# A change to a kernel

A Trainium2 kernel in raw Bass. Each change is traced through the code before it is run; then its result is given, and at the end why.

## The inputs

From the reference program:

~~~python
D_MODEL = 1024
BATCH = 1
SEQ = 256
DEPTH = 2
GRID_W = 64
CTX_LEN = 256
HEAD_DIM = 64
ROPE_BASE = 10000.0
NORM_EPS = 1e-6
GN_EPS = 1e-5
NEG_INF = -1e30
NA_HEADS = D_MODEL // HEAD_DIM // 2
NA_ROWS = 8
NA_COLS = 16
RET_HEADS = D_MODEL // HEAD_DIM // 2
RET_CHUNK = 128
W_A = NA_HEADS * HEAD_DIM
W_B = RET_HEADS * HEAD_DIM
AB_SPLITS = (W_A, 2 * W_A, 3 * W_A, 3 * W_A + W_B, 3 * W_A + 2 * W_B, 3 * W_A + 3 * W_B)
AB_IN = 3 * W_A + 4 * W_B
AB_OUT = W_A + W_B
SWA_Q_HEADS = D_MODEL // HEAD_DIM
SWA_KV_HEADS = 4
SWA_WINDOW = 128
SWA_Q_W = SWA_Q_HEADS * HEAD_DIM
SWA_KV_W = SWA_KV_HEADS * HEAD_DIM
SWA_IN = SWA_Q_W + 2 * SWA_KV_W
SWA_OUT = SWA_Q_W
PEER_HEADS = 8
PEER_KEYS = 128
PEER_EXPERTS = PEER_KEYS * PEER_KEYS
PEER_TOPK = 16
PEER_QDIM = 256
PEER_BLOCK = 128
kernel_name = 'hybrid_na_retention_swa_peer'
_drawn_inputs = setup_inputs
def setup_inputs(seed: int = 0) -> dict:
    key = jax.random.key(seed)
    ks = jax.random.split(key, 24)
    f32 = jnp.float32
    n_even = (DEPTH + 1) // 2
    n_odd = DEPTH // 2
    nrm = lambda k, shape, s: jax.random.normal(k, shape, f32) * s
    base_decay = jnp.log(-jnp.log1p(-jnp.power(2.0, -5.0 - jnp.arange(RET_HEADS, dtype=f32))))
    return {
        'x': nrm(ks[0], (BATCH, SEQ, D_MODEL), 1.0),
        'c': nrm(ks[1], (BATCH, D_MODEL), 1.0),
        'ctx': nrm(ks[2], (BATCH, CTX_LEN, D_MODEL), 1.0),
        'c_ctx': nrm(ks[3], (D_MODEL,), 1.0),
        'mod_w': nrm(ks[4], (DEPTH, D_MODEL, 6 * D_MODEL), D_MODEL ** -0.5),
        'mod_b': nrm(ks[5], (DEPTH, 6 * D_MODEL), 0.02),
        'norm1_g': 1.0 + nrm(ks[6], (DEPTH, D_MODEL), 0.02),
        'norm2_g': 1.0 + nrm(ks[7], (DEPTH, D_MODEL), 0.02),
        'ab_w_in': nrm(ks[8], (n_even, D_MODEL, AB_IN), D_MODEL ** -0.5),
        'ab_w_out': nrm(ks[9], (n_even, AB_OUT, D_MODEL), AB_OUT ** -0.5),
        'na_q_norm': 1.0 + nrm(ks[10], (n_even, HEAD_DIM), 0.02),
        'na_k_norm': 1.0 + nrm(ks[11], (n_even, HEAD_DIM), 0.02),
        'na_rpb': nrm(ks[12], (n_even, NA_HEADS, 2 * NA_ROWS - 1, 2 * NA_COLS - 1), 0.1),
        'ret_log_decay': base_decay[None, None, :] + nrm(ks[13], (n_even, 2, RET_HEADS), 0.05),
        'swa_w_in': nrm(ks[14], (n_odd, D_MODEL, SWA_IN), D_MODEL ** -0.5),
        'swa_w_out': nrm(ks[15], (n_odd, SWA_OUT, D_MODEL), SWA_OUT ** -0.5),
        'swa_q_norm': 1.0 + nrm(ks[16], (n_odd, HEAD_DIM), 0.02),
        'swa_k_norm': 1.0 + nrm(ks[17], (n_odd, HEAD_DIM), 0.02),
        'swa_sink': nrm(ks[18], (n_odd, SWA_Q_HEADS), 0.5),
        'peer_w_q': nrm(ks[19], (DEPTH, D_MODEL, PEER_HEADS * PEER_QDIM), D_MODEL ** -0.5),
        'peer_sub_keys': nrm(ks[20], (DEPTH, PEER_HEADS, 2, PEER_KEYS, PEER_QDIM // 2), (PEER_QDIM // 2) ** -0.5),
        'peer_u': nrm(ks[21], (DEPTH, PEER_EXPERTS, D_MODEL), D_MODEL ** -0.5),
        'peer_v': nrm(ks[22], (DEPTH, PEER_EXPERTS, D_MODEL), 0.5),
    }
def setup_inputs(seed=0):
    import zlib
    import numpy as np
    out = dict(_drawn_inputs(seed))
    spreads = {}
    factors = {'na_q_norm': 5.492,
     'na_k_norm': 4.765,
     'na_rpb': 3.386,
     'swa_q_norm': 8.0,
     'swa_k_norm': 8.0,
     'swa_sink': 8.0}
    for name, (base, spread) in spreads.items():
        noise = np.random.default_rng([zlib.crc32(name.encode()), seed]).standard_normal(out[name].shape)
        drawn = base * np.exp(spread * noise) if base else spread * noise
        out[name] = __import__('jax').numpy.asarray(drawn.astype(out[name].dtype))
    for name, factor in factors.items():
        out[name] = (out[name] * factor).astype(out[name].dtype)
    return out
~~~

## The kernel

This version passes the check below. Parts that the changes do not touch are left out, as marked.

~~~python
from contextlib import ExitStack
import numpy as np
import concourse.bass as bass
from concourse import mybir
ALU = mybir.AluOpType
ACT = mybir.ActivationFunctionType
AX = mybir.AxisListType.X
F32 = mybir.dt.float32
U32 = mybir.dt.uint32
P = 128
D = 1024
KC = D // P
TOK = 256
NT = 2 * TOK // P
HD = 64
# ... lines 16 to 18 left out
NEG = -1e30
LOWEST = -3.4e38
HEADS0 = 8
HEADS1, KV1 = 16, 4
BLK = 512
NW = 3
PH = 8
TOPK = 16
NU = 6
NV = 6
# ... lines 29 to 34 stand in the diff
T_IOTA = T_DIST + 2 * TOK
T_PERM = T_IOTA + TOPK
T_SUM4 = T_PERM + P
T_MASK = T_SUM4 + 2
T_END = T_MASK + 7 * P
def constant_table():
# ... lines 41 to 46 left out
    rope = np.concatenate([np.cos(ang), -np.sin(ang), np.sin(ang)], axis=1)
    t[:, T_ROPE:T_DIST] = rope.reshape(2, P, 96).transpose(1, 0, 2).reshape(P, 192)
# ... lines 49 to 56 stand in the diff
    t[8 * (n // 32) + 32 * (n // 8 % 4) + n % 8, T_PERM + n] = 1.0
    return t
# ... lines 59 to 71 left out
    total, at, out = sum(costs), 0.0, []
# ... lines 73 to 76 left out
def backbone(nc, a, out):
    with ExitStack() as ctx:
        def sb(name, shape, dt=F32):
            return ctx.enter_context(nc.sbuf_tensor(name, shape, dt))
        def sem(name):
            return ctx.enter_context(nc.semaphore(name))
        PASS = [(0, [2, 3]), (0, [0, 1]), (1, [0]), (1, [1])]
        NORM = [(0, [2, 3]), (0, [0, 1]), (1, [2, 3]), (1, [0]), (1, [1])]
        KIND0 = ["q", "k", "v", "rq", "rk", "rv", "gate"]
        UNITS, U_OF = [], []
        for l, tl in NORM:
            a0 = len(UNITS)
            if l == 0:
# ... lines 90 to 106 stand in the diff
        RET = [0, HEADS0, 3 * HEADS0]
        RMS = {k: n for n, k in enumerate([("n1", 0), ("n2", 0), ("n1", 1), ("n2", 1), ("n1", 2), ("n1", 3),
                                           ("n1", 4), ("n2", 2), ("n2", 3)])}
        ROW = {k: n for n, k in enumerate([(p, w) for p in range(4) for w in ("g1", "g2", "A2", "sh2")
                                           if (p, w) != (3, "g2")])}
        VEC = {"g1": 2, "sh2": 3, "A2": 4, "g2": 5}
        X = sb("resid", [P, NT, D])
        W = sb("wring", [P, NW, 2048])
        G2 = sb("g2_rows", [P, 2, D])
        TB = sb("table", [P, T_MASK])
        VC = sb("vec_cols", [P, P])
        MC = [sb(f"mod_cols{l}", [P, 48, 2]) for l in range(2)]
        SC = sb("silu_c", [P, KC, 32])
        gains = sb("gains", [P, 4, HD])
        LG = sb("log_gamma", [P, 4, 16])
# ... lines 122 to 127 stand in the diff
        TOPI = sb("top_idx", [P, 3, 16, TOPK], U32)
        IDX = sb("idx", [P, NR, TOPK], U32)
        BEST = sb("best", [P, NR, TOPK])
        EXPS = sb("exps", [P, NR, TOPK])
        EZ = sb("exp_sum", [P, 3, NR])
# ... lines 133 to 141 left out
        H2 = sb("h2", [P, 3, D])
        AR = sb("arena", [P, 18432])
        PS = ctx.enter_context(nc.psum_tensor("ps", [P, 8, 512], F32))
        ident = TB[:, T_ID:T_ID + P]
        perm = TB[:, T_PERM:T_SUM4]
        def view(a0, n, pattern, **k):
            return AR[:, a0:a0 + n].rearrange(pattern, **k)
        QA = view(0, 2048, "p (w c n) -> p w c n", w=2, c=4)
        KA = view(2048, 4096, "p (w c n) -> p w c n", w=2, c=4)
        VA = view(6144, 4096, "p (w t n) -> p w t n", w=2, t=NT)
        SK = view(0, 2048, "p (h n) -> p h n", h=16)
        K1T = view(2048, 2048, "p (c n) -> p c n", c=4)
        V1 = view(4096, 1024, "p (t n) -> p t n", t=NT)
        MASK = AR[:, 5120:5120 + 7 * P]
        Q1T = view(6144, 2048, "p (t c n) -> p t c n", t=2, c=8)
        O = view(10240, 2048, "p (t n) -> p t n", t=2)
        XN = O
        HT = view(12288, 2048, "p (k n) -> p k n", k=KC)
        M0 = 14336
# ... lines 161 to 163 left out
        PB = view(M0, 1024, "p (b n) -> p b n", b=2)
        PT = view(M0 + 1024, 1024, "p (b k n) -> p b k n", b=2, k=4)
        NB = view(M0 + 2048, 2048, "p (b t n) -> p b t n", b=2, t=2)
        ST = view(M0, 2048, "p (b w n) -> p b w n", b=2, w=2)
# ... lines 168 to 176 stand in the diff
            return PS[:, 6 if l == 0 and b >= 4 else b % 2, :]
        def MT(l):
            return PS[:, 7 if l == 0 else 5, :]
        QTB = view(M0, 512, "p (b n) -> p b n", b=2)
        ld_tab, ld_x, ld_row, ld_g = sem("ld_tab"), sem("ld_x"), sem("ld_row"), sem("ld_g")
        setup_t, setup_sc, sc_zero, dv = sem("setup_t"), sem("setup_sc"), sem("sc_zero"), sem("dve_chain")
        ld_mask = sem("ld_mask")
# ... lines 184 to 186 left out
        row_mm, row_ev = sem("row_mm"), sem("row_ev")
        n_ms, n_rt, n_rs = sem("n_ms"), sem("n_rt"), sem("n_rs")
        n1_xn, n1_tr, n1_ev = sem("n1_xn"), sem("n1_tr"), sem("n1_ev")
        pr_half, pr_mm, pr_free, pr_sq, pr_ms = sem("pr_half"), sem("pr_mm"), sem("pr_free"), sem("pr_sq"), sem("pr_ms")
# ... lines 191 to 196 stand in the diff
        op_tr, op_ev, op_half, op_mm, op_x = sem("op_tr"), sem("op_ev"), sem("op_half"), sem("op_mm"), sem("op_x")
        sk_in, n2_h, n2_tr, n2_ev = sem("sk_in"), sem("n2_h"), sem("n2_tr"), sem("n2_ev")
        pq_mm, pq_ev, ps_mm, tp_done = sem("pq_mm"), sem("pq_ev"), sem("ps_mm"), sem("tp_done")
# ... lines 200 to 204 left out
        v_used, tile_added, st_out = sem("v_used"), sem("tile_added"), sem("st_out")
        blocks = []
        def group(kind, l, n, b, split, freed):
            for half in range(2):
                blocks.append(((kind, n, b, half), kind, l, b, split, half, freed[half]))
        for n in range(4):
            group("mod", 0, 0, n, "K", [(mod_mm, 2 * n + 1), (mod_mm, 2 * n + 2)])
        def in_groups(j):
# ... lines 213 to 219 stand in the diff
                group("out", PASS[p][0], p, b, "K", [(op_half, o0 + nt * (b + 1)), (op_mm, o0 + nt * (b + 1))])
# ... lines 221 to 228 left out
        for n in range(12):
            group("mod", 1, 1, n, "K", [(mod_mm, 24 + 2 * n + 1), (mod_mm, 24 + 2 * n + 2)])
# ... lines 231 to 236 stand in the diff
            n = place[key]
            eng.wait_ge(w_in[n % NW], 16 * (n // NW + 1))
            return W[:, n % NW, :]
        def c_norm(j):
            return [2.0] + [0.5 * len(NORM[j][1])] * 4
# ... lines 242 to 249 stand in the diff
        def c_out(p):
            nt = len(PASS[p][1])
            return [1.8] + [0.5] * (2 * nt) + [6.8] * (2 * nt)
        def c_prep(p):
            nt = len(PASS[p][1])
            return [1.8] * 3 + [2.5] + [0.5] * (4 * nt) + [1.95 * nt] * 16 + [0.5]
        def table_of(*parts):
            out = {}
            for costs, first, last in parts:
                for s in spread(costs, first, last):
                    out[s] = out.get(s, 0) + 1
# ... lines 261 to 272 stand in the diff
                yield from s
# ... lines 274 to 283 left out
        def steps_at(T0, slot, steps):
            for _ in range(BESIDE[T0].get(slot, 0)):
                next(steps)
# ... lines 287 to 344 left out
        def _(pe):
            def turn(dst, src, n=P):
                return nc.tensor.transpose(dst, src, ident[0:n, 0:n])
            def ada(l, blocks_of_ada):
                for b in blocks_of_ada:
                    if l == 0 and b >= 5:
                        pe.wait_ge(mod_row, b)
                    for half in range(2):
                        w = w_wait(pe, ("mod", l, b, half)).rearrange("p (k n) -> p k n", n=512)
                        for q in range(4):
                            mm = nc.tensor.matmul(MP(l, b)[32 * q:32 * q + 32, :], SC[:, 4 * half + q, :], w[:, q, :],
                                                  start=half == 0, stop=half == 1, skip_group_check=True)
                        mm.then_inc(mod_mm, 1)
                        if half == 0 and b > blocks_of_ada[0]:
                            mod_turn(l, b - 1)
                        yield
                mod_turn(l, blocks_of_ada[-1])
                yield
# ... lines 363 to 371 left out
            def row(p, which):
                l, tl = PASS[p]
                c, v, n = tl[0] // 2, VEC[which], ROW[p, which]
                pe.wait_ge(mc_done, l + 2)
                if n:
                    pe.wait_ge(row_ev, n)
                for k in range(KC):
                    mm = nc.tensor.matmul(PS[:, 4 + k // 4, (k % 4) * P:(k % 4 + 1) * P],
                                          MC[l][:, v * KC + k, c:c + 1].broadcast_to([P, P]), ident, start=True, stop=True)
                mm.then_inc(row_mm, 1)
            def norm1(j):
                yield
                tl = NORM[j][1]
                nt = len(tl)
# ... lines 386 to 391 stand in the diff
                        pe.wait_ge(n1_ev, u - 1)
                    for kk in range(2):
                        for e in range(nt):
                            mm = turn(PS[:, 2 + m % 2, (kk * nt + e) * P:(kk * nt + e + 1) * P],
                                      XN[:, tl[e] % 2, (2 * m + kk) * P:(2 * m + kk + 1) * P])
                    mm.then_inc(n1_tr, 1)
# ... lines 398 to 407 stand in the diff
                        if u >= 3:
                            pe.wait_ge(pr_free, u - 2)
# ... lines 410 to 416 left out
                    if m >= u0 and UNITS[m][3] in TURNED:
                        n = turned[m]
                        pe.wait_ge(pr_qn, n + 1)
                        if n >= 2:
                            pe.wait_ge(pr_ev, n - 1)
                        for c in range(4):
# ... lines 423 to 471 stand in the diff
                        for c, kt in enumerate(kts):
                            val = VA[:, 0, kt, h * HD:(h + 1) * HD] if l == 0 else V1[:, kt, (h // 4) * HD:(h // 4 + 1) * HD]
# ... lines 474 to 479 stand in the diff
                pe.wait_ge(at_o, I_OF[p][1])
                pe.wait_ge(at_exp, I_OF[p][1])
# ... lines 482 to 506 left out
            def outp(p):
                l, tl = PASS[p]
# ... lines 509 to 516 stand in the diff
                    if n >= 2:
# ... lines 518 to 523 left out
                for u in range(2 * nt):
# ... lines 525 to 527 left out
                    for half in range(2):
# ... lines 529 to 532 left out
                        mm.then_inc((op_half, op_mm)[half], 1)
                    yield
            def prep(p):
# ... lines 536 to 542 stand in the diff
                pe.wait_ge(op_x, 2 * (t0 + nt))
# ... lines 544 to 603 left out
            turn(PS[:, 7, 0:16], W[0:16, 2, P:2 * P], 16).then_inc(setup_t, 1)
            pe.wait_ge(setup_sc, 1)
            for _ in chain(ada(0, range(4)), norm1(0), proj(0), beside(chain(attn(0), ret(0)), ada(0, range(4, 12))), outp(0)):
# ... lines 607 to 617 stand in the diff
                act.dma_start(NB[:, h % 2, :, 0:TOK], a["nab"][h].rearrange("(t p) n -> p t n", p=P)).then_inc(nb_in[h % 2], 16)
            def root(which, n, tl):
                act.wait_ge(n_ms, RMS[which, n] + 1)
                lo, hi = tl[0], tl[-1] + 1
                nc.scalar.activation(st[:, 2, lo:hi], st[:, 1, lo:hi], ACT.Sqrt).then_inc(n_rt, 1)
            def ada(l, bs):
                for b in bs:
                    yield
                    act.wait_ge(mod_mm, 24 * l + 2 * b + 2)
                    if b >= 2:
                        act.wait_ge(mod_tr, 12 * l + b - 1)
                    nc.scalar.activation(MR(l, b), MP(l, b), ACT.Copy).then_inc(mod_row, 1)
                    yield
                yield
            def norm1(j):
                l, tl = NORM[j]
                root("n1", j, tl)
                act.wait_ge(n_rs, RMS["n1", j] + 1)
                for t in tl:
                    nc.scalar.activation(XN[:, t % 2, :], X[:, t, :], ACT.Copy, scale=st[:, 3, t:t + 1]).then_inc(n1_xn, 1)
                yield
                for m in range(4):
# ... lines 640 to 645 stand in the diff
                        wd = 256 if UNITS[u][3] == "kv" else 512
                        act.wait_ge(pr_mm, u + 1)
# ... lines 648 to 658 left out
                    if m >= u0 and UNITS[m][3] in TURNED:
# ... lines 660 to 663 left out
                        if l == 0:
# ... lines 665 to 700 stand in the diff
                act.wait_ge(lg_done, 1)
# ... lines 702 to 722 left out
            def outp(p):
                l, tl = PASS[p]
                nt, t0 = len(tl), T_OF[p]
                yield
                for n in range(2 * nt):
                    t, q = tl[n // 2], n % 2
                    act.wait_ge(op_tr, 2 * t0 + n + 1)
                    if n == 0 and p < 3:
                        act.dma_start(SK, a["subk"][l]).then_inc(sk_in, 16)
                    nc.scalar.activation(HT[:, 4 * q:4 * q + 4, (t % 2) * P:(t % 2 + 1) * P],
                                         PS[:, 2 + n % 2, :].rearrange("p (c n) -> p c n", c=4), ACT.Copy).then_inc(op_ev, 1)
                    yield
                for u in range(2 * nt):
                    yield
# ... lines 737 to 777 left out
            def gathers(T0, T1_, steps):
                exps(8 * T0)
                exps(8 * T0 + 1)
                for slot in range(S1 * T0, S1 * T1_ + LAG):
                    if slot % TOPK == 0 and S1 * T0 < slot <= S1 * T1_:
# ... lines 783 to 789 stand in the diff
                    if slot % TOPK == 4 and 8 * T0 + 2 <= g < 8 * T1_:
                        exps(g)
                assert next(steps, "end") == "end"
# ... lines 793 to 802 left out
            nc.scalar.activation(LG[:, 0, :], LG[:, 3, :], ACT.Exp).then_inc(lg_e, 1)
            act.wait_ge(ld_x, 32)
            for _ in chain(ada(0, range(4)), norm1(0), proj(0), beside(chain(attn(0), ret(0)), ada(0, range(4, 12))), outp(0)):
# ... lines 806 to 816 stand in the diff
            def link(ins):
                count[0] += 1
                ins.then_inc(dv, 1)
                v.wait_ge(dv, count[0])
# ... lines 821 to 830 left out
            def row(dst, p, which):
                n = ROW[p, which]
                v.wait_ge(row_mm, n + 1)
                nc.vector.tensor_copy(dst, PS[:, 4:6, :].rearrange("p b n -> p (b n)")).then_inc(row_ev, 1)
# ... lines 835 to 846 left out
            def ada(l, bs):
                for _ in range(2 * len(bs)):
                    yield
                mod_cols(l, bs[0], bs[-1] + 1)
                yield
# ... lines 852 to 881 left out
            def heads(x):
                return x.rearrange("p (h d) -> p h d", d=HD)
# ... lines 884 to 894 left out
            def part_b(u):
# ... lines 896 to 941 left out
                for e in range(2):
                    if t < 2:
                        ins = nc.vector.tensor_tensor(q4[:, :, e, :], heads(T1[:, 0:256]), heads(T2[:, 0:256]), ALU.add)
                    else:
                        ins = nc.vector.tensor_copy(q4[:, :, e, :], heads(base))
# ... lines 947 to 967 stand in the diff
                            ins = nc.vector.tensor_reduce(neg_max, PS[:, i % 2, 0:nk], AX, ALU.max, negate=True)
                        else:
                            if i - 2 >= i0:
                                v.wait_ge(at_tr, i - 1)
                            if l == 0:
# ... lines 973 to 985 stand in the diff
                        nc.vector.tensor_copy(PT[:, m % 2, 0:nk // P, :], PS[:, 2 + m % 2, 0:nk].rearrange("p (k n) -> p k n", n=P))\
                          .then_inc(at_pT, 1)
                    if i - 2 >= i0:
# ... lines 989 to 1000 stand in the diff
                if n >= 1:
# ... lines 1002 to 1005 left out
            def ret(p):
# ... lines 1007 to 1039 left out
                for t in range(2):
                    oc = heads(OC[:, t, :])
                    link(nc.vector.tensor_tensor(oc, oc, gst[:, 3, t, :].unsqueeze(2).broadcast_to([P, 8, HD]), ALU.mult))
                    nc.vector.tensor_tensor(O[:, t, 512:1024], OC[:, t, :], O[:, t, 512:1024], ALU.mult).then_inc(rt_o, 1)
                v.wait_ge(rt_o, 2 * p + 2)
                yield
# ... lines 1046 to 1053 stand in the diff
                v.wait_ge(row_ev, ROW[p, "g1"] + 1)
                for u in range(2 * nt):
# ... lines 1056 to 1076 stand in the diff
                    v.wait_ge(u_dot, S1 * (t0 + nt - 3))
                rms("n2", p, tl, lambda t: H2[:, (t0 + tl.index(t)) % 3, :])
# ... lines 1079 to 1086 stand in the diff
                    yield
                for hp in range(17):
# ... lines 1089 to 1161 left out
            def add_tile(T):
# ... lines 1163 to 1170 left out
                ins.then_inc(tile_added, 1)
                v.wait_ge(tile_added, T + 1)
            def gathers(T0, T1_, steps):
# ... lines 1174 to 1180 stand in the diff
                        add_tile(slot // S1 - 1)
                    if slot >= S1 * T1_:
# ... lines 1183 to 1207 left out
            mod_cols(0, 0, 4)
            for _ in chain(n0, proj(0), beside(chain(attn(0), ret(0)), ada(0, range(4, 12))), outp(0)):
# ... lines 1210 to 1220 stand in the diff
def kernel(**inputs):
# ... lines 1222 to 1244 left out
~~~

## The check

Each version is built for the chip and then run in the instruction-level simulator with its race detector on. The run must end, and the outputs must be finite and agree with the reference within bounds. A version can fail by a data race, a semaphore race, a deadlock, NaN or inf, wrong values, a read of memory that it has not written, or a refusal by the build. The simulator fills memory that was never written with NaN and refuses most reads of bytes that still belong to an earlier tile. The race detector takes semaphore waits and drains, with what follows from them, as order. Queue order serves between TensorE's matmuls and transposes, except in the row-tile case below; on another engine it does not order a compute instruction's write after an earlier compute instruction's read, whatever the distance. It also counts as data races, when nothing orders them, two engines on one PSUM bank and 32-partition quadrant, reads included; two matmuls from different row tiles of one tiling mode into one bank and quadrant; and two Pool instructions in which different Q7 cores both read or both write the same 16 partitions, the cores being counted from each operand's start partition. A wait on an engine's compute instruction covers its earlier compute instructions. Most reads of SBUF or PSUM bytes last written under another tensor's name are refused, padding included.

## Change 1, to the kernel above

~~~diff
--- before.py
+++ after.py
@@ -29,6 +29,7 @@
 NR = 4
 PAIR = 2 * TOPK
 LAG = PAIR + 4
+ACT_AFTER, DVE_AFTER = 1, 2
 T_ID = 0
 T_ROPE = T_ID + P
 T_DIST = T_ROPE + 2 * 96
@@ -49,8 +50,8 @@
     i, j = np.arange(TOK)[None, :], np.arange(TOK)[:, None]
     t[:, T_DIST:T_DIST + 2 * TOK] = (i - j).reshape(2, P, TOK).transpose(1, 0, 2).reshape(P, 2 * TOK)
     out = np.abs(i - j) > WINDOW
-    t[:, T_MASK:T_MASK + P] = np.where(out, NEG, 0.0)[P:, :P]
-    t[:, T_MASK + 4 * P:T_MASK + 5 * P] = np.where(out, NEG, 0.0)[:P, P:]
+    t[:, T_MASK + 2 * P:T_MASK + 3 * P] = np.where(out, NEG, 0.0)[P:, :P]
+    t[:, T_MASK + 6 * P:T_END] = np.where(out, NEG, 0.0)[:P, P:]
     t[:, T_IOTA:T_PERM] = np.arange(TOPK)
     t[:, T_SUM4:T_MASK] = np.arange(P)[:, None] % 32 == np.arange(2)
     n = np.arange(P)
@@ -90,17 +91,24 @@
                 UNITS += [(0, g, t, k) for g, k in enumerate(KIND0) for t in tl]
             else:
                 UNITS += [(1, 2, t, "kv") for t in tl]
-                if tl[0] < 2:
-                    UNITS += [(1, g, t, "q") for g in range(2) for t in tl]
+                if tl[0] == 0:
+                    UNITS += [(1, g, 0, "q") for g in range(2)]
             U_OF.append((a0, len(UNITS)))
+        UNITS += [(1, g, 1, "q") for g in range(2)]
+        U_OF.append((U_OF[-1][1], len(UNITS)))
         NORMED, TURNED = ("q", "k", "kv"), ("q", "k", "kv", "rq", "rk")
         normed = [sum(u[3] in NORMED for u in UNITS[:n]) for n in range(len(UNITS) + 1)]
         turned = [sum(u[3] in TURNED for u in UNITS[:n]) for n in range(len(UNITS) + 1)]
         ITEMS, I_OF = [], []
-        for l, tl in PASS:
+        for l, heads_of, tl in ((0, HEADS0, [2, 3]), (0, HEADS0, [0, 1]), (1, HEADS1, [0]), (1, KV1, [0]), (1, HEADS1, [1])):
             a0 = len(ITEMS)
-            ITEMS += [(l, h, t) for h in range((HEADS0, HEADS1)[l]) for t in tl]
+            ITEMS += [(l, h, t) for h in range(heads_of) for t in tl]
             I_OF.append((a0, len(ITEMS)))
+        EARLY, LATE = 2, 3
+        LAST_I = [I_OF[n][1] for n in (0, 1, LATE, 4)]
+        J_OF = [0, 1, 3, 4, 5]
+        KEYS1 = [2, 3, 0, 1]
+        LATE_S = [(0, 1), (6, 7)]
         XN_OF = np.cumsum([0] + [len(tl) for _, tl in NORM]).tolist()
         T_OF = np.cumsum([0] + [len(tl) for _, tl in PASS]).tolist()
         TILE = [(l, t) for l, tl in PASS for t in tl]
@@ -122,6 +130,7 @@
         sink = sb("sink", [P, 2, HEADS1])
         st = sb("stats", [P, 4, NT])
         sums = sb("sums", [P, 3, 16])
+        late = sb("late_sums", [P, 4, 16])
         gst = sb("gn_stats", [P, 4, 2, 8])
         nst = sb("unit_stats", [P, 2, 3, 8])
         TOPV = sb("top_vals", [P, 3, 16, TOPK])
@@ -168,9 +177,10 @@
         DC = view(M0 + 2048, 1024, "p (w n) -> p w n", w=2)
         DT = view(M0 + 3072, 1024, "p (w n) -> p w n", w=2)
         OC = view(M0, 1024, "p (t n) -> p t n", t=2)
-        G1 = AR[:, M0:M0 + 1024]
+        G1 = [AR[:, M0:M0 + 1024] if p != 2 else AR[:, 8192:9216] for p in range(4)]
         YT = view(M0 + 1024, 1024, "p (b n) -> p b n", b=2)
-        ROWS2 = view(M0 + 2048, 2048, "p (w n) -> p w n", w=2)
+        A2 = [AR[:, M0 + 2048:M0 + 3072] if p != 2 else AR[:, 9216:10240] for p in range(4)]
+        SH2 = AR[:, M0 + 3072:M0 + 4096]
         def MR(l, b):
             return VB[:, b % 2, 0:512] if l == 0 else AR[:, M0 + 2048 + 512 * (b % 2):M0 + 2560 + 512 * (b % 2)]
         def MP(l, b):
@@ -191,6 +201,7 @@
         pr_rt, pr_qn, pr_tr, pr_ev, pr_gate = sem("pr_rt"), sem("pr_qn"), sem("pr_tr"), sem("pr_ev"), sem("pr_gate")
         at_s, at_max, at_exp, at_tr = sem("at_s"), sem("at_max"), sem("at_exp"), sem("at_tr")
         at_pT, at_pv, at_o = sem("at_pT"), sem("at_pv"), sem("at_o")
+        at_d, at_a = sem("at_d"), sem("at_a")
         nb_in = [sem(f"nb_in{i}") for i in range(2)]
         rt_arg, rt_exp, rt_dc, rt_s = sem("rt_arg"), sem("rt_exp"), sem("rt_dc"), sem("rt_s")
         rt_m, rt_pv, rt_var, rt_sd, rt_o = sem("rt_m"), sem("rt_pv"), sem("rt_var"), sem("rt_sd"), sem("rt_o")
@@ -213,7 +224,7 @@
             u0, u1 = U_OF[j]
             for g in dict.fromkeys(UNITS[u][1] for u in range(u0, u1)):
                 last = max(u for u in range(u0, u1) if UNITS[u][1] == g)
-                group("in", NORM[j][0], j, g, "K", [(pr_half, last + 1), (pr_mm, last + 1)])
+                group("in", UNITS[u0][0], j, g, "K", [(pr_half, last + 1), (pr_mm, last + 1)])
         def out_groups(p):
             nt, o0 = len(PASS[p][1]), 2 * T_OF[p]
             for b in range(2):
@@ -231,6 +242,7 @@
         for j in (2, 3, 4):
             in_groups(j)
         out_groups(2)
+        in_groups(5)
         out_groups(3)
         place = {b[0]: n for n, b in enumerate(blocks)}
         def w_wait(eng, key):
@@ -242,8 +254,8 @@
         def c_proj(j):
             u0, u1 = U_OF[j]
             return [7.2] * (u1 - u0) + [0.5] * 2
-        def c_attn(p):
-            i0, i1 = I_OF[p]
+        def c_attn(n):
+            i0, i1 = I_OF[n]
             return [2.9] * (i1 - i0) + [1.0] * 2
         def c_ret(p):
             return [4.0] * (HEADS0 + 1) + [2.0]
@@ -261,12 +273,13 @@
             return out
         S1 = TOPK * 8
         c1 = c_norm(1) + c_proj(1) + c_attn(1) + c_ret(1) + c_out(1) + c_prep(1)
-        c3 = c_attn(3) + c_out(3) + c_prep(3)
+        c2 = c_norm(3) + c_proj(3) + c_attn(EARLY) + [1.0] * 4
+        c3 = c_proj(5) + c_attn(4) + c_out(3) + c_prep(3)
         WINDOWS = [(0, 4), (4, 6)]
         READY = [3 + 1 + 4 * len(tl) + 5 for _, tl in PASS]
         BESIDE = {0: table_of((c_prep(0)[READY[0]:], 1, 19), (c1, 19, 14 * TOPK + 8),
                               ([3.4] * 24 + [1.0], 2 * S1, 3 * S1), (c_norm(2) + c_proj(2), 3 * S1, 3 * S1 + 24),
-                              (c_norm(3) + c_proj(3), 3 * S1 + LAG + 4, 4 * S1 - 10)),
+                              (c2, 3 * S1 + LAG + 4, 4 * S1 + LAG - 8)),
                   4: table_of((c_prep(2)[READY[2]:], 4 * S1 + 1, 4 * S1 + 13), (c3, 4 * S1 + 13, 4 * S1 + 6 * TOPK + 8))}
         def chain(*steps):
             for s in steps:
@@ -386,6 +399,8 @@
                 pe.wait_ge(n1_xn, XN_OF[j + 1])
                 pe.wait_ge(*[(mc_done, 1), (tp_done, 16), (tp_done, 32), (pr_ev, turned[U_OF[2][1]]),
                              (pr_ev, turned[U_OF[3][1]])][j])
+                if j == 4:
+                    pe.wait_ge(at_pT, I_OF[EARLY][1])
                 for m in range(4):
                     u = 4 * j + m
                     if m >= 2:
@@ -398,10 +413,16 @@
                     yield
             def proj(j):
                 u0, u1 = U_OF[j]
-                pe.wait_ge(n1_ev, 4 * j + 4)
+                pe.wait_ge(n1_ev, 4 * min(j, 4) + 4)
                 if j:
-                    pe.wait_ge(pq_ev, 16 * min(j, 2))
-                    pe.wait_ge(row_ev, ROW[min(j, 2) - 1, "sh2"] + 1)
+                    done = (0, 1, 2, 2, 2, 3)[j]
+                    pe.wait_ge(pq_ev, 16 * done)
+                    pe.wait_ge(tp_done, 16 * done)
+                    pe.wait_ge(row_ev, ROW[done - 1, "sh2"] + 1)
+                if j == 4:
+                    pe.wait_ge(at_max, I_OF[EARLY][1])
+                    pe.wait_ge(at_o, I_OF[EARLY][1])
+                    pe.wait_ge(row_ev, ROW[2, "sh2"] + 1)
                 for u in range(u0, u1 + 2):
                     if u < u1:
                         l, g, t, kind = UNITS[u]
@@ -423,49 +444,39 @@
                             mm = turn(PS[:, 2 + n % 2, c * P:(c + 1) * P], QN[:, n % 2, c * P:(c + 1) * P])
                         mm.then_inc(pr_tr, 1)
                     yield
-            def keep_busy(p):
-                if p == 2:
-                    nc.tensor.matmul(PS[:, 6, 0:TOK], ident, TB[:, T_DIST:T_DIST + TOK], start=True, stop=True)
-            def attn(p):
-                i0, i1 = I_OF[p]
-                j = [0, 1, 4, 4][p]
+            def keep_busy():
+                nc.tensor.matmul(PS[:, 7, TOK:2 * TOK], ident, TB[:, T_DIST:T_DIST + TOK], start=True, stop=True)
+            def attn(n):
+                i0, i1 = I_OF[n]
+                j = J_OF[n]
                 pe.wait_ge(pr_ev, turned[U_OF[j][1]])
                 pe.wait_ge(pr_free, U_OF[j][1])
-                if p == 2:
-                    pe.wait_ge(tile_added, 4)
-                    pe.wait_ge(ld_mask, 16)
-                if p == 3:
-                    pe.wait_ge(tp_done, 48)
-                    pe.wait_ge(pq_ev, 48)
-                    pe.wait_ge(row_ev, ROW[2, "sh2"] + 1)
                 for i in range(i0, i1 + 2):
                     if i < i1:
                         l, h, t = ITEMS[i]
                         lo = HD * (h % 2)
                         if l == 0:
                             q, k = QA[lo:lo + HD, 0, h // 2, (t % 2) * P:(t % 2 + 1) * P], KA[lo:lo + HD, 0, h // 2, :]
+                            k = k[:, TOK:] if t >= 2 else k
                         else:
                             q, k = Q1T[lo:lo + HD, t, h // 2, :], K1T[lo:lo + HD, h // 4, :]
+                            k = k[:, 0:3 * P] if n == EARLY else k
                         if i >= 2:
                             pe.wait_ge(at_max if ITEMS[i - 2][2] < 2 else at_exp, i - 1)
-                        if t >= 2:
-                            mm = nc.tensor.matmul(PS[:, i % 2, 0:TOK], q, k[:, TOK:], start=True, stop=True)
-                        else:
-                            mm = nc.tensor.matmul(PS[:, i % 2, :], q, k, start=True, stop=True)
-                        mm.then_inc(at_s, 1)
-                    keep_busy(p)
+                        nk = {0: TOK, EARLY: 3 * P}.get(n, 2 * TOK)
+                        nc.tensor.matmul(PS[:, i % 2, 0:nk], q, k, start=True, stop=True).then_inc(at_s, 1)
                     if i0 <= i - 1 < i1:
                         m = i - 1
                         pe.wait_ge(at_exp, m + 1)
                         if m >= 2:
                             pe.wait_ge(at_pT, m - 1)
-                        for c in range(4 if ITEMS[m][2] < 2 else 2):
+                        for c in range({0: 2, EARLY: 3}.get(n, 4)):
                             mm = turn(PS[:, 2 + m % 2, c * P:(c + 1) * P], PB[:, m % 2, c * P:(c + 1) * P])
                         mm.then_inc(at_tr, 1)
                     if i - 2 >= i0:
                         m = i - 2
                         l, h, t = ITEMS[m]
-                        kts = [0, 1, 2, 3] if t < 2 else [2, 3]
+                        kts = {0: [2, 3], 1: [0, 1, 2, 3], EARLY: KEYS1[0:3], 4: KEYS1}[n]
                         pe.wait_ge(at_pT, m + 1)
                         if m >= 2:
                             pe.wait_ge(at_o, m - 1)
@@ -474,6 +485,45 @@
                             mm = nc.tensor.matmul(PS[:, 4 + m % 2, 0:HD], PT[:, m % 2, c, :], val,
                                                   start=c == 0, stop=c == len(kts) - 1)
                         mm.then_inc(at_pv, 1)
+                    yield
+            def attn_late():
+                i0, i1 = I_OF[LATE]
+                pe.wait_ge(pr_ev, turned[U_OF[4][1]])
+                pe.wait_ge(pr_free, U_OF[4][1])
+                pe.wait_ge(tile_added, 4)
+                for i in range(i0, i1 + 2):
+                    if i < i1:
+                        if i - 2 >= i0:
+                            pe.wait_ge(at_max, i - 1)
+                        for e in range(4):
+                            h = 4 * (i - i0) + e
+                            lo = HD * (h % 2)
+                            mm = nc.tensor.matmul(PS[:, LATE_S[i % 2][e % 2], e // 2 * P:(e // 2 + 1) * P], Q1T[lo:lo + HD, 0, h // 2, :],
+                                                  K1T[lo:lo + HD, h // 4, 3 * P:4 * P], start=True, stop=True)
+                        mm.then_inc(at_s, 1)
+                    keep_busy()
+                    if i0 <= i - 1 < i1:
+                        m = i - 1
+                        pe.wait_ge(at_exp, m + 1)
+                        if m - 2 >= i0:
+                            pe.wait_ge(at_pT, m - 1)
+                        for e in range(4):
+                            mm = turn(PS[:, 2 + m % 2, e * P:(e + 1) * P], PB[:, m % 2, e * P:(e + 1) * P])
+                        mm.then_inc(at_tr, 1)
+                    if i - 2 >= i0:
+                        m = i - 2
+                        g = m - i0
+                        pe.wait_ge(at_pT, m + 1)
+                        for e in range(4):
+                            c = (g % 2) * 4 + e
+                            mm = nc.tensor.matmul(PS[:, 4 + g // 2, c * HD:(c + 1) * HD], PT[:, m % 2, e, :],
+                                                  V1[:, 1, g * HD:(g + 1) * HD], start=True, stop=True)
+                        mm.then_inc(at_pv, 1)
+                    yield
+            def rows2():
+                pe.wait_ge(at_o, I_OF[EARLY][1])
+                for which in ("g1", "g2", "A2", "sh2"):
+                    row(2, which)
                     yield
             def ret(p):
                 per = p + 1
@@ -509,8 +559,9 @@
                 nt, t0 = len(tl), T_OF[p]
                 if l == 0:
                     pe.wait_ge(rt_o, 2 * p + 2)
-                pe.wait_ge(at_o, I_OF[p][1])
-                row(p, "g1")
+                pe.wait_ge(at_o, LAST_I[p])
+                if p != 2:
+                    row(p, "g1")
                 yield
                 for n in range(2 * nt):
                     t, q = tl[n // 2], n % 2
@@ -536,7 +587,7 @@
                 l, tl = PASS[p]
                 nt, t0 = len(tl), T_OF[p]
                 for which in ("g2", "A2", "sh2"):
-                    if (p, which) in ROW:
+                    if p != 2 and (p, which) in ROW:
                         row(p, which)
                     yield
                 yield
@@ -607,11 +658,11 @@
                 pass
             rest = ready(0, prep(0))
             gathers(0, 4, chain(rest, norm1(1), proj(1), attn(1), ret(1), outp(1), prep(1),
-                                ada(1, range(12)), norm1(2), proj(2), norm1(3), proj(3)))
-            for _ in chain(norm1(4), proj(4), attn(2), outp(2)):
+                                ada(1, range(12)), norm1(2), proj(2), norm1(3), proj(3), attn(EARLY), rows2()))
+            for _ in chain(norm1(4), proj(4), attn_late(), outp(2)):
                 pass
             rest = ready(2, prep(2))
-            gathers(4, 6, chain(rest, attn(3), outp(3), prep(3)))
+            gathers(4, 6, chain(rest, proj(5), attn(4), outp(3), prep(3)))
         @block.scalar
         def _(act):
             def load_bias(h):
@@ -640,6 +691,10 @@
                     yield
             def proj(j):
                 u0, u1 = U_OF[j]
+                if j == 4:
+                    act.wait_ge(at_tr, I_OF[EARLY][1])
+                if j == 5:
+                    act.wait_ge(ps_mm, 48)
                 for u in range(u0, u1 + 2):
                     if u < u1 and UNITS[u][3] in NORMED:
                         n = normed[u]
@@ -665,36 +720,55 @@
                             dst = (QA[:, int(kind == "rq"), :, e * P:(e + 1) * P] if kind in ("q", "rq")
                                    else KA[:, int(kind == "rk"), :, t * P:(t + 1) * P])
                         else:
-                            dst = Q1T[:, t, 4 * g:4 * g + 4, :] if kind == "q" else K1T[:, :, t * P:(t + 1) * P]
+                            dst = Q1T[:, t, 4 * g:4 * g + 4, :] if kind == "q" else K1T[:, :, (t + 2) % 4 * P:((t + 2) % 4 + 1) * P]
                         nc.scalar.activation(dst, PS[:, 2 + n % 2, :].rearrange("p (c n) -> p c n", c=4), ACT.Copy,
                                              scale=HD ** -0.5 if kind in ("q", "rq") else 1.0).then_inc(pr_ev, 1)
                     yield
-            def attn(p):
-                i0, i1 = I_OF[p]
-                l = PASS[p][0]
-                j = [0, 1, 4, 4][p]
+            def attn(n):
+                i0, i1 = I_OF[n]
+                l = ITEMS[i0][0]
+                j = J_OF[n]
                 act.wait_ge(pr_free, U_OF[j][1])
                 act.wait_ge(pr_ms, normed[U_OF[j][1]])
                 if l == 0:
                     nc.scalar.activation(O[:, :, 512:1024], O[:, :, 512:1024], ACT.Silu).then_inc(pr_gate, 1)
-                if p == 1:
+                if n == 1:
                     act.wait_ge(pr_qn, turned[U_OF[j][1]])
                     load_bias(0)
                     load_bias(1)
                 for i in range(i0, i1 + 2):
                     if i < i1:
                         _, h, t = ITEMS[i]
-                        nk = TOK if t >= 2 else 2 * TOK
+                        nk = {0: TOK, EARLY: 3 * P}.get(n, 2 * TOK)
                         act.wait_ge(at_max, i + 1)
                         if t >= 2 and i - 2 >= i0:
                             act.wait_ge(at_tr, i - 1)
-                        if p == 1 and t == 0 and 1 <= h < HEADS0 - 1:
+                        if n == 1 and t == 0 and 1 <= h < HEADS0 - 1:
                             load_bias(h + 1)
                         if l == 1:
                             nc.scalar.activation(sums[:, 2, i % 16:i % 16 + 1], sink[:, 0, h:h + 1], ACT.Exp, bias=sums[:, 1, i % 16:i % 16 + 1])
-                        nc.scalar.activation(PB[:, i % 2, 0:nk], PS[:, i % 2, 0:nk] if t >= 2 else PB[:, i % 2, :], ACT.Exp,
+                        nc.scalar.activation(PB[:, i % 2, 0:nk], PS[:, i % 2, 0:nk] if t >= 2 else PB[:, i % 2, 0:nk], ACT.Exp,
                                              scale=1.0 if t >= 2 else -1.0, bias=sums[:, 1, i % 16:i % 16 + 1],
                                              accum_out=sums[:, 0, i % 16:i % 16 + 1]).then_inc(at_exp, 1)
+                    yield
+            def attn_late():
+                i0, i1 = I_OF[LATE]
+                for i in range(i0, i1 + 2):
+                    if i < i1:
+                        act.wait_ge(at_max, i + 1)
+                        for e in range(4):
+                            h = 4 * (i - i0) + e
+                            ins = nc.scalar.activation(PB[:, i % 2, e * P:(e + 1) * P], PB[:, i % 2, e * P:(e + 1) * P], ACT.Exp,
+                                                       scale=-1.0, bias=late[:, 0, h:h + 1], accum_out=late[:, 1, h:h + 1])
+                        ins.then_inc(at_exp, 1)
+                        g = i - i0
+                        if g % 2:
+                            act.wait_ge(at_d, g // 2 + 1)
+                            a = late[:, 2, 8 * (g // 2):8 * (g // 2) + 8]
+                            nc.scalar.activation(a, a, ACT.Exp).then_inc(at_a, 1)
+                    yield
+            def rows2():
+                for _ in range(4):
                     yield
             def ret(p):
                 dist = TB[:, T_DIST:T_DIST + 2 * TOK]
@@ -783,7 +857,7 @@
                         g = slot // TOPK - 1
                         act.wait_ge(u_dot, slot)
                         nc.scalar.activation(av_[:, 1, g % 2, :], av_[:, 0, g % 2, :], ACT.Gelu).then_inc(act_done, 1)
-                    steps_at(T0, slot, steps)
+                    steps_at(T0, slot - ACT_AFTER, steps)
                     if slot % PAIR == 2 and S1 * T0 + PAIR < slot < S1 * T1_ + PAIR:
                         spread_out(slot // PAIR - 1)
                     g = slot // TOPK + 1
@@ -806,11 +880,11 @@
                 pass
             rest = ready(0, prep(0))
             gathers(0, 4, chain(rest, norm1(1), proj(1), attn(1), ret(1), outp(1), prep(1),
-                                ada(1, range(12)), norm1(2), proj(2), norm1(3), proj(3)))
-            for _ in chain(norm1(4), proj(4), attn(2), outp(2)):
+                                ada(1, range(12)), norm1(2), proj(2), norm1(3), proj(3), attn(EARLY), rows2()))
+            for _ in chain(norm1(4), proj(4), attn_late(), outp(2)):
                 pass
             rest = ready(2, prep(2))
-            gathers(4, 6, chain(rest, attn(3), outp(3), prep(3)))
+            gathers(4, 6, chain(rest, proj(5), attn(4), outp(3), prep(3)))
         @block.vector
         def _(v):
             count = [0]
@@ -947,21 +1021,25 @@
                 ins.then_inc(pr_qn, 1)
             def proj(j):
                 u0, u1 = U_OF[j]
+                if j == 4:
+                    v.wait_ge(at_pv, I_OF[EARLY][1])
                 for u in range(u0, u1 + 2):
                     if u < u1 and UNITS[u][3] in NORMED:
                         part_a(u)
                     if u0 <= u - 1 < u1:
                         part_b(u - 1)
                     yield
-            def attn(p):
-                i0, i1 = I_OF[p]
-                l = PASS[p][0]
-                if p == 1:
+            def attn(n):
+                i0, i1 = I_OF[n]
+                l = ITEMS[i0][0]
+                if n == 1:
                     link(nc.vector.memset(NB[:, :, :, TOK:2 * TOK], 0.0))
+                if n == EARLY:
+                    v.wait_ge(ld_mask, 16)
+                nk = {0: TOK, EARLY: 3 * P}.get(n, 2 * TOK)
                 for i in range(i0, i1 + 2):
                     if i < i1:
                         _, h, t = ITEMS[i]
-                        nk = TOK if t >= 2 else 2 * TOK
                         v.wait_ge(at_s, i + 1)
                         neg_max = sums[:, 1, i % 16:i % 16 + 1]
                         if t >= 2:
@@ -973,13 +1051,12 @@
                                 v.wait_ge(nb_in[h % 2], 16 * (h // 2 + 1))
                                 bias, least = NB[:, h % 2, t, :], 3.4e38
                             else:
-                                bias, least = MASK[:, 3 * P * (1 - t):3 * P * (1 - t) + 4 * P], sink[:, 1, h:h + 1]
-                            ins = nc.vector.tensor_tensor_reduce(PB[:, i % 2, :], PS[:, i % 2, :], bias, -1.0, least,
+                                bias, least = MASK[:, 3 * P:6 * P] if n == EARLY else MASK[:, 0:4 * P], sink[:, 1, h:h + 1]
+                            ins = nc.vector.tensor_tensor_reduce(PB[:, i % 2, 0:nk], PS[:, i % 2, 0:nk], bias, -1.0, least,
                                                                  ALU.add, ALU.min, neg_max)
                         ins.then_inc(at_max, 1)
                     if i0 <= i - 1 < i1:
                         m = i - 1
-                        nk = TOK if ITEMS[m][2] >= 2 else 2 * TOK
                         v.wait_ge(at_tr, m + 1)
                         if m >= 2:
                             v.wait_ge(at_pv, m - 1)
@@ -989,12 +1066,68 @@
                         m = i - 2
                         _, h, t = ITEMS[m]
                         v.wait_ge(at_pv, m + 1)
-                        if l == 1:
-                            link(nc.vector.tensor_tensor(sums[:, 0, m % 16:m % 16 + 1], sums[:, 0, m % 16:m % 16 + 1], sums[:, 2, m % 16:m % 16 + 1], ALU.add))
-                        link(nc.vector.reciprocal(sums[:, 2, m % 16:m % 16 + 1], sums[:, 0, m % 16:m % 16 + 1]))
-                        nc.vector.tensor_scalar(O[:, t % 2, h * HD:(h + 1) * HD], PS[:, 4 + m % 2, 0:HD], sums[:, 2, m % 16:m % 16 + 1],
-                                                None, ALU.mult).then_inc(at_o, 1)
-                    yield
+                        total = sums[:, 0, m % 16:m % 16 + 1]
+                        into = O[:, t % 2, h * HD:(h + 1) * HD]
+                        if n == EARLY:
+                            nc.vector.tensor_tensor(total, total, sums[:, 2, m % 16:m % 16 + 1], ALU.add)
+                            nc.vector.tensor_copy(into, PS[:, 4 + m % 2, 0:HD]).then_inc(at_o, 1)
+                        else:
+                            if l == 1:
+                                link(nc.vector.tensor_tensor(total, total, sums[:, 2, m % 16:m % 16 + 1], ALU.add))
+                            link(nc.vector.reciprocal(sums[:, 2, m % 16:m % 16 + 1], total))
+                            nc.vector.tensor_scalar(into, PS[:, 4 + m % 2, 0:HD], sums[:, 2, m % 16:m % 16 + 1],
+                                                    None, ALU.mult).then_inc(at_o, 1)
+                    yield
+            def attn_late():
+                i0, i1 = I_OF[LATE]
+                for i in range(i0, i1 + 2):
+                    if i < i1:
+                        g = i - i0
+                        v.wait_ge(at_s, i + 1)
+                        if i - 2 >= i0:
+                            v.wait_ge(at_tr, i - 1)
+                        for e in range(4):
+                            h = 4 * g + e
+                            ins = nc.vector.tensor_tensor_reduce(PB[:, i % 2, e * P:(e + 1) * P],
+                                                                 PS[:, LATE_S[i % 2][e % 2], e // 2 * P:(e // 2 + 1) * P],
+                                                                 MASK[:, 6 * P:7 * P], -1.0, sums[:, 1, h:h + 1],
+                                                                 ALU.add, ALU.min, late[:, 0, h:h + 1])
+                        ins.then_inc(at_max, 1)
+                        if g % 2:
+                            w = slice(8 * (g // 2), 8 * (g // 2) + 8)
+                            v.wait_ge(at_max, i + 1)
+                            nc.vector.tensor_tensor(late[:, 2, w], late[:, 0, w], sums[:, 1, w], ALU.subtract).then_inc(at_d, 1)
+                    if i0 <= i - 1 < i1:
+                        m = i - 1
+                        v.wait_ge(at_tr, m + 1)
+                        if m - 2 >= i0:
+                            v.wait_ge(at_pv, m - 1)
+                        nc.vector.tensor_copy(PT[:, m % 2, :, :], PS[:, 2 + m % 2, :].rearrange("p (k n) -> p k n", n=P))\
+                          .then_inc(at_pT, 1)
+                    if i - 2 >= i0 and (i - 2 - i0) % 2:
+                        e = (i - 2 - i0) // 2
+                        w = slice(8 * e, 8 * e + 8)
+                        old = late[:, 2, w].unsqueeze(2).broadcast_to([P, 8, HD])
+                        o = heads(O[:, 0, 512 * e:512 * e + 512])
+                        v.wait_ge(at_a, e + 1)
+                        nc.vector.tensor_tensor(o, o, old, ALU.mult)
+                        link(nc.vector.tensor_tensor(late[:, 3, w], sums[:, 0, w], late[:, 2, w], ALU.mult))
+                        link(nc.vector.tensor_tensor(late[:, 3, w], late[:, 3, w], late[:, 1, w], ALU.add))
+                        v.wait_ge(at_pv, i - 1)
+                        nc.vector.reciprocal(late[:, 3, w], late[:, 3, w])
+                        link(nc.vector.tensor_tensor(o, o, heads(PS[:, 4 + e, :]), ALU.add))
+                        nc.vector.tensor_tensor(o, o, late[:, 3, w].unsqueeze(2).broadcast_to([P, 8, HD]), ALU.mult).then_inc(at_o, 2)
+                    yield
+            def rows2():
+                row(G1[2], 2, "g1")
+                yield
+                v.wait_ge(tile_added, 2)
+                row(G2[:, 0, :], 2, "g2")
+                yield
+                row(A2[2], 2, "A2")
+                yield
+                row(SH2, 2, "sh2")
+                yield
             def decay_arg(p, h):
                 dist = TB[:, T_DIST:T_DIST + 2 * TOK]
                 n = HEADS0 * p + h
@@ -1046,8 +1179,9 @@
             def outp(p):
                 l, tl = PASS[p]
                 nt, t0 = len(tl), T_OF[p]
-                v.wait_ge(at_tr, I_OF[p][1])
-                row(G1, p, "g1")
+                v.wait_ge(at_tr, LAST_I[p])
+                if p != 2:
+                    row(G1[p], p, "g1")
                 yield
                 for n in range(2 * nt):
                     yield
@@ -1056,21 +1190,21 @@
                     b, t = u // nt, tl[u % nt]
                     v.wait_ge(op_mm, 2 * t0 + u + 1)
                     xs = X[:, t, b * BLK:(b + 1) * BLK]
-                    link(nc.vector.tensor_tensor(YT[:, u % 2, :], PS[:, u % 2, :], G1[:, b * BLK:(b + 1) * BLK], ALU.mult))
+                    link(nc.vector.tensor_tensor(YT[:, u % 2, :], PS[:, u % 2, :], G1[p][:, b * BLK:(b + 1) * BLK], ALU.mult))
                     nc.vector.tensor_tensor(xs, xs, YT[:, u % 2, :], ALU.add).then_inc(op_x, 1)
                     v.wait_ge(op_x, 2 * t0 + u + 1)
                     yield
             def prep(p):
                 l, tl = PASS[p]
                 nt, t0 = len(tl), T_OF[p]
-                if (p, "g2") in ROW:
-                    if p == 2:
-                        v.wait_ge(tile_added, 2)
-                    row(G2[:, (0, 1, 0)[p], :], p, "g2")
-                yield
-                row(ROWS2[:, 0, :], p, "A2")
-                yield
-                row(ROWS2[:, 1, :], p, "sh2")
+                if p < 2:
+                    row(G2[:, p, :], p, "g2")
+                yield
+                if p != 2:
+                    row(A2[p], p, "A2")
+                yield
+                if p != 2:
+                    row(SH2, p, "sh2")
                 yield
                 v.wait_ge(row_ev, ROW[p, "sh2"] + 1)
                 if t0 + nt > 3:
@@ -1079,8 +1213,8 @@
                 for e, t in enumerate(tl):
                     h2 = H2[:, (t0 + e) % 3, :]
                     link(nc.vector.scalar_tensor_tensor(out=h2, in0=X[:, t, :], scalar=st[:, 3, t:t + 1],
-                                                        in1=ROWS2[:, 0, :], op0=ALU.mult, op1=ALU.mult))
-                    nc.vector.tensor_tensor(h2, h2, ROWS2[:, 1, :], ALU.add).then_inc(n2_h, 1)
+                                                        in1=A2[p], op0=ALU.mult, op1=ALU.mult))
+                    nc.vector.tensor_tensor(h2, h2, SH2, ALU.add).then_inc(n2_h, 1)
                 v.wait_ge(n2_h, t0 + nt)
                 yield
                 for n in range(4 * nt):
@@ -1174,7 +1308,7 @@
                 route(8 * T0)
                 route(8 * T0 + 1)
                 for slot in range(S1 * T0, S1 * T1_ + LAG):
-                    steps_at(T0, slot, steps)
+                    steps_at(T0, slot - DVE_AFTER, steps)
                     if slot % TOPK == 1 and S1 * T0 + TOPK < slot <= S1 * T1_ + 1:
                         weigh(slot // TOPK - 1)
                     if slot % S1 == LAG and slot - S1 >= S1 * T0 and slot < S1 * T1_:
@@ -1210,11 +1344,11 @@
                 pass
             rest = ready(0, prep(0))
             gathers(0, 4, chain(rest, norm1(1), proj(1), attn(1), ret(1), outp(1), prep(1),
-                                ada(1, range(12)), norm1(2), proj(2), norm1(3), proj(3)))
-            for _ in chain(norm1(4), proj(4), attn(2), outp(2)):
+                                ada(1, range(12)), norm1(2), proj(2), norm1(3), proj(3), attn(EARLY), rows2()))
+            for _ in chain(norm1(4), proj(4), attn_late(), outp(2)):
                 pass
             rest = ready(2, prep(2))
-            gathers(4, 6, chain(rest, attn(3), outp(3), prep(3)))
+            gathers(4, 6, chain(rest, proj(5), attn(4), outp(3), prep(3)))
 _INS = ["x", "c", "ctx", "c_ctx", "mod_w", "mod_b", "norm1_g", "norm2_g", "ab_w_in", "ab_w_out", "na_q_norm",
         "na_k_norm", "ret_log_decay", "swa_w_in", "swa_w_out", "swa_q_norm", "swa_k_norm", "swa_sink",
         "peer_w_q"]
~~~

### Trace

1. Hunks in order.
- `ACT_AFTER, DVE_AFTER = 1, 2`: shifts of step emission in `gathers`.
- MASK table: blocks 0 and 4 move to blocks 2 and 6.
- UNITS: the "q" units of tile 1 become group 5. ITEMS gains EARLY (16 heads) and LATE (4 items). New `LAST_I`, `J_OF`, `KEYS1`, `LATE_S`.
- New tensor `late`. `G1[2]` = AR 8192:9216, `A2[2]` = AR 9216:10240, `SH2`.
- Semaphores `at_d`, `at_a`. `in_groups(5)` enters the W ring. Costs `c2`, `c3`.
- PE: new waits in `norm1(4)` and `proj`. `keep_busy` goes to bank 7, columns 256:512. `attn(n)`, `attn_late` (banks 0, 1, 6, 7, 2, 3, 4, 5), `rows2`, `outp`, `prep`, chains.
- ACT: `proj` waits, rotated K1T columns, `attn`, `attn_late`, shifted `steps_at`.
- DVE: `proj(4)` wait, `attn`, `attn_late`, `rows2`, `outp`, `prep`, shifted `steps_at`.

2. Numbers. I_OF = (0,16), (16,32), (32,48), (48,52), (52,68). LAST_I = [16, 32, 52, 68]. `at_o` reaches 48 after EARLY and gains 2+2 in LATE, giving 52. `at_s`, `at_max`, `at_exp`, `at_tr`, `at_pT`, `at_pv` gain 4 each in LATE. EARLY has i % 16 = h, so `sums[:, ·, h]` is indexed by head as `attn_late` expects. U_OF: (0,14), (14,28), (28,30), (30,33), (33,34), (34,36).

3. Layout and mask. `(t + 2) % 4` puts tiles 2, 3, 0, 1 in K1T blocks 0, 1, 2, 3, which equals `KEYS1`. EARLY reads blocks 0:3, written by `proj(2)` and `proj(3)`, with MASK blocks 3 to 5, which the printed table lines leave untouched. LATE reads block 3 (tile 1 keys) with block 6 = `[:P, P:]`. `attn(4)` reads blocks 0 to 3, with block 2 = `[P:, :P]` against tile 0 keys. The pairing is consistent. `v.wait_ge(ld_mask, 16)` sits on the engine that reads MASK.

4. Arithmetic. With scale −1 and min, `late0 = min(sums1, −score)` is the new negative maximum. `late2 = late0 − sums1` = old max − new max ≤ 0, so Exp stays finite. o = (o·a + PV) / (sums0·a + late1), and the sink term is already inside `total`. A fully masked row gives 1e30 in PB, Exp gives 0, a = 1. No NaN arises.

5. Does O tile 0 collide with XN in `norm1(4)`? That norm writes `XN[:, 1]` only. `norm1(3)` wrote `XN[:, 0]`, read by PE before `n1_tr`, and the EARLY copies follow `at_pv` from later PE work. Closed.

6. Step counts. `c2` = 5 + (3+2) + 18 + 4; `attn` yields 18 times and `rows2` 4 times on all three engines. `c3` = 4 + 18 + the rest. Last slot of `c2` is at most 512+36−8 = 540; DVE emits it at 542, and the loop runs to 547. The assert on "end" holds. Whether the shifts of 1 and 2 close a wait cycle with `u_dot` or `weigh` depends on gather lines that are left out.

7. Same-engine pairs on DVE in EARLY. `tensor_tensor(total, …)` has no link, but the next instruction carries `at_o`, and a wait covers earlier instructions. ACT rewrites column m % 16 only in `attn(4)`, far behind `at_o` 52. The read of `sums[:, 2]` follows `at_pv` m+1, which follows `at_exp` m+1. In `attn_late`, `sums[:, 0, w]` is read after link waits on DVE, so it is covered. The unlinked `o*old` is covered by the next link; the unlinked `reciprocal` by the link on the add.

8. `rows2` on DVE overwrites `SH2` = M0+3072:M0+4096, the range of MR(1) at M0+2048..3072 being disjoint. G1[2] and A2[2] lie in old VA, dead since `ret(1)`; Q1T ends at 8192. PE waits `at_o` 48 before using banks 4 and 5, and `row` waits `row_ev` n. ROW order g1, g2, A2, sh2 is kept. Does `proj(4)` use SH2's bytes as scratch (T1, T2, QN)? Those views are in lines 161 to 163, left out.

9. Score matmuls of `attn_late`. Heads e = 0, 2 have `lo` = 0, heads e = 1, 3 have `lo` = 64. i = 48: banks 0 (lo 0), 1 (lo 64). i = 49: banks 6 (lo 0), 7 (lo 64). Each bank sees a single row tile in this mode. Bank 6 and 7 are first written at i = 49, behind `pe.wait_ge(tile_added, 4)`. Banks 0 and 1 are reused at i = 50 behind `at_max` 49. Closed for these.

10. `keep_busy` now writes `PS[:, 7, 256:512]` on all 128 partitions, once per trip. Before the change bank 6 had no reader during `attn(2)`. Now DVE reads bank 7 for odd i: e = 1 reads `PS[:, 7, 0:128]`, e = 3 reads `PS[:, 7, 128:256]`. The Trainium skill, "PSUM — Partial Sum Buffer", states that two engines on one bank and quadrant collide even on disjoint columns, and the check counts that as a race. PE by hand:
- i = 48: scores into banks 0, 1, `at_s` = 49; `keep_busy` into bank 7. No reader of bank 7 yet.
- i = 49: scores into 6, 7; the last matmul carries `at_s` = 50; then `keep_busy()` writes bank 7 with no wait before it. DVE passes `v.wait_ge(at_s, 50)` and issues four `tensor_tensor_reduce`, two on bank 7.
Is the DVE read ordered after that `keep_busy`? `at_s` 50 covers the scores and earlier matmuls, not the later one. The only other DVE wait, `at_tr` i−1, is skipped at i = 49 since 47 < 48. Earlier DVE waits reach at most `at_s` 49 on PE. Is `keep_busy` ordered after the read? PE has not waited on `at_max` 50; its waits so far are `pr_ev`, `pr_free`, `tile_added`. Neither order exists.
- i = 50: PE waits `at_max` 49 only, then `keep_busy` hits bank 7 again, while the reads of i = 49 end at `at_max` 50. `at_exp` 50 is awaited only after that `keep_busy`. Second unordered pair.
- i = 51: `at_s` = 52, `keep_busy`, DVE reads bank 7 after `at_s` 52 and `at_tr` 50, both earlier on PE. Third pair. At i = 52 the fourth: PE has seen only `at_exp` 51.
These pairs are unordered on every schedule.

11. PV matmuls in `attn_late`: m = 48, 49 write bank 4, m = 50, 51 bank 5. DVE reads bank 4 at i = 51 after `at_pv` 50 and bank 5 at i = 53 after `at_pv` 52, so no PE write remains on the bank being read. The first bank 4 write follows the `row_ev` wait of `proj(4)`. Each matmul is its own start/stop group on its own columns.

12. Removed waits: `tp_done` 48, `pq_ev` 48 and `row_ev` of old p = 3 reappear in `proj(5)` through `done` = 3. ACT `proj(5)` waits `ps_mm` 48. `tile_added` 2 moves into DVE `rows2`. `late` adds 256 bytes a partition; the total cannot be formed.

13. Weighing. Values, counts and indices agree. A cycle from the shifted slots is possible but rests on unseen lines, and would come earlier if present in the first `gathers` window. The conflict of step 10, PE `keep_busy` against DVE reads on bank 7, is certain from the printed lines. The forecast is a data race at i = 49 of `attn_late`.

Verdict before the run: it fails with a data race (chance of passing: 6 in 100).

### Result

The version failed with a data race.

~~~text
PsumBankConflict: PSUM bank conflict (core 0): DVE READ(ps) and the earlier PE WRITE(ps) both use PSUM bank 7, partitions 0-31, and nothing orders them: the earlier instruction is PE instruction #2780 and engine DVE is only synchronized with PE instructions through #2779.
Prior Instruction I-10228 :  PE Matmult out=[dt.float32@ps_set+3840:[[4096, 128], [1, 256]]] in=[dt.float32@table_set+320:[[978, 128], [1, 256]], dt.float32@table_set:[[978, 128], [1, 128]]] start_tensor_calc=True stop_tensor_calc=True tile_size=(128, 128) tile_position=(0, 0) 
Current Instruction I-17022 : DVE TENSOR_TENSOR_REDUCE_ADD_MIN out=[dt.float32@arena_set+14976:[[18432, 128], [1, 128]], dt.float32@late_sums_set+5:[[64, 128], [1, 1]]] in=[dt.float32@ps_set+3584:[[4096, 128], [1, 128]], dt.float32@arena_set+5888:[[18432, 128], [1, 128]], dt.float32@sums_set+21:[[48, 128], [1, 1]], -1] isa_opcode=174 verify=True op_name=TENSOR_TENSOR_REDUCE_ADD_MIN rd1_en=True subdim=0 shape=CustomDveShape.TTSS imm2=0.0 row=2 perf_max=0 stateful=False 
~~~

## Trying a fix

Step 10 found this. The earlier PE instruction #2780 is its `keep_busy` write (ps offset 3840, bank 7, column 256), one past #2779, where DVE's wait stops; the DVE read starts at 3584, bank 7, column 0, for head 5. Bank 5 has no such reader.

~~~diff
--- before.py
+++ after.py
@@ -446,5 +446,5 @@
                     yield
             def keep_busy():
-                nc.tensor.matmul(PS[:, 7, TOK:2 * TOK], ident, TB[:, T_DIST:T_DIST + TOK], start=True, stop=True)
+                nc.tensor.matmul(PS[:, 5, TOK:2 * TOK], ident, TB[:, T_DIST:T_DIST + TOK], start=True, stop=True)
             def attn(n):
                 i0, i1 = I_OF[n]
~~~

DVE reads bank 5 only at i = 53 after `at_pv` 52, which follows the last `keep_busy`. PV of m = 51 overwrites columns 256:512 afterwards; columns 0:256 keep their data. Earlier readers are behind `pr_free` 34 and `row_ev`, likely covering the left-out projection lines. Space and counts stay unchanged. A hidden second fault in `attn_late`, in SH2's overlap with projection scratch or in the shifted slots is the main risk, so passing is likely but not certain. Chance of passing: 77 in 100.

The patched version passed the check.

The run confirms that bank 5 clears the reported pair and that nothing else in the check fails; the patched version was not run on a chip. The patch cures the fault: `keep_busy` stays in every trip, with no wait added. Bank 7 could stay behind an added PE wait on the `at_max` of the trip's own reads; that form was not run. That `pr_free` covers the projection's readers was guessed from left-out lines.

## Why change 1 failed

The rule comes from the check and from the Trainium skill, "PSUM — Partial Sum Buffer": two engines on one bank and quadrant collide even on disjoint columns. Before the change, `keep_busy` wrote bank 6, which no printed line of `attn` reads, so no wait inside that loop was needed for it. By the skill, an overlap on the chip raises `PSUM_COLLISION`, status 1004, and readers mostly get wrong data; not run on a chip.

The trace in hindsight. Step 10 decided it, with its first pair. In step 9, "Bank 6 and 7 are first written at i = 49" holds for the score matmuls only: `keep_busy()` already writes bank 7 at i = 48, as step 10 says. The further bank 7 pairs at i = 50 to 52 were not reported; the patched version removes them too. Step 11 holds, and with `keep_busy` in bank 5 the same `at_pv` 52 orders it before the DVE read of that bank at i = 53. Steps 6, 8 and 12 rested on left-out lines, and step 6's bound of 540 on the unprinted body of `spread`. The patched version leaves the shifted slots and `SH2` unchanged, so those doubts close for the simulator.

To carry over. When a filler matmul is moved to another PSUM bank, list every VectorE and ScalarE read or write of that bank that shares a 32-partition quadrant with the filler and is not already ordered against it, whatever its columns. The filler must be ordered after the previous of these accesses, as by a wait, and before the next, as by standing ahead of the matmul whose increment they wait on. Its columns must hold nothing that is still needed, and as it has `start=True`, no accumulation group may be open in that bank and those quadrants.
